# A change to a kernel

A Trainium2 kernel in raw Bass. Each change is traced through the code before it is run; then its result is given, and at the end why.

## The inputs

From the reference program:

~~~python
D_MODEL = 1024
BATCH = 1
SEQ = 256
DEPTH = 2
CHUNK = 64
Q_BLOCK = 128
N_MIXERS = 2
ATTN_HEADS = 8
ATTN_HEAD_DIM = D_MODEL // (2 * ATTN_HEADS)
ALIBI_MAX_BIAS = 8.0
MLSTM_INNER = 2 * D_MODEL
MLSTM_HEADS = 4
MLSTM_HEAD_DIM = MLSTM_INNER // MLSTM_HEADS
MLSTM_CONV = 4
QKV_BLOCK = 4
FFN_DENSE = ((8 * D_MODEL // 3 + 127) // 128) * 128
N_EXPERTS = 8
TOP_K = 2
FFN_EXPERT = 7 * D_MODEL // 2
N_ATTN_LAYERS = (DEPTH + 1) // 2
N_MLSTM_LAYERS = DEPTH // 2
NORM_EPS = 1e-6
kernel_name = 'hybrid_diffattn_mlstm_moe_trunk'
_drawn_inputs = setup_inputs
def setup_inputs(seed: int = 0) -> dict:
    key = jax.random.key(seed)
    ks = jax.random.split(key, 32)
    f32 = jnp.float32
    D, NA, NM = D_MODEL, N_ATTN_LAYERS, N_MLSTM_LAYERS
    DI, NH, DA = MLSTM_INNER, MLSTM_HEADS, ATTN_HEAD_DIM
    G = DI // QKV_BLOCK
    def nrm(k, shape, scale):
        return jax.random.normal(k, shape, f32) * scale
    b_gate = jnp.concatenate([nrm(ks[19], (NM, NH), 0.1),
                              jnp.linspace(3.0, 6.0, NH, dtype=f32)[None, :] + nrm(ks[20], (NM, NH), 0.1)], axis=-1)
    return {
        'x': nrm(ks[0], (BATCH, SEQ, D), 1.0),
        'c': nrm(ks[1], (BATCH, D), 1.0),
        'mod_w': nrm(ks[2], (DEPTH, D, 6 * D), D ** -0.5),
        'mod_b': nrm(ks[3], (DEPTH, 6 * D), 0.02),
        'norm_g': 1.0 + nrm(ks[4], (DEPTH, 4, D), 0.05),
        'attn_w_in': nrm(ks[5], (NA, D, 3 * D), D ** -0.5),
        'attn_w_out': nrm(ks[6], (NA, D, D), D ** -0.5),
        'attn_lambda': nrm(ks[7], (NA, 4, DA), 0.1),
        'attn_subln': 1.0 + nrm(ks[8], (NA, 2 * DA), 0.05),
        'ffn_w_gate': nrm(ks[9], (NA, D, FFN_DENSE), D ** -0.5),
        'ffn_w_up': nrm(ks[10], (NA, D, FFN_DENSE), D ** -0.5),
        'ffn_w_down': nrm(ks[11], (NA, FFN_DENSE, D), FFN_DENSE ** -0.5),
        'mlstm_w_in': nrm(ks[12], (NM, D, 2 * DI), D ** -0.5),
        'mlstm_conv_w': nrm(ks[13], (NM, MLSTM_CONV, DI), MLSTM_CONV ** -0.5),
        'mlstm_conv_b': nrm(ks[14], (NM, DI), 0.02),
        'mlstm_w_q': nrm(ks[15], (NM, G, QKV_BLOCK, QKV_BLOCK), QKV_BLOCK ** -0.5),
        'mlstm_w_k': nrm(ks[16], (NM, G, QKV_BLOCK, QKV_BLOCK), QKV_BLOCK ** -0.5),
        'mlstm_w_v': nrm(ks[17], (NM, G, QKV_BLOCK, QKV_BLOCK), QKV_BLOCK ** -0.5),
        'mlstm_w_gate': nrm(ks[18], (NM, 3 * DI, 2 * NH), (3 * DI) ** -0.5),
        'mlstm_b_gate': b_gate,
        'mlstm_skip': 1.0 + nrm(ks[21], (NM, DI), 0.05),
        'mlstm_norm': 1.0 + nrm(ks[22], (NM, DI), 0.05),
        'mlstm_w_out': nrm(ks[23], (NM, DI, D), DI ** -0.5),
        'moe_w_router': nrm(ks[24], (NM, D, N_EXPERTS), D ** -0.5),
        'moe_b_router': nrm(ks[25], (NM, N_EXPERTS), 0.01),
        'moe_w_gate': nrm(ks[26], (NM, N_EXPERTS, D, FFN_EXPERT), D ** -0.5),
        'moe_w_up': nrm(ks[27], (NM, N_EXPERTS, D, FFN_EXPERT), D ** -0.5),
        'moe_w_down': nrm(ks[28], (NM, N_EXPERTS, FFN_EXPERT, D), FFN_EXPERT ** -0.5),
    }
def setup_inputs(seed=0):
    import zlib
    import numpy as np
    out = dict(_drawn_inputs(seed))
    spreads = {}
    factors = {}
    for name, (base, spread) in spreads.items():
        noise = np.random.default_rng([zlib.crc32(name.encode()), seed]).standard_normal(out[name].shape)
        drawn = base * np.exp(spread * noise) if base else spread * noise
        out[name] = __import__('jax').numpy.asarray(drawn.astype(out[name].dtype))
    for name, factor in factors.items():
        out[name] = (out[name] * factor).astype(out[name].dtype)
    return out
~~~

## The kernel

This version passes the check below. Parts that the changes do not touch are left out, as marked.

~~~python
from collections import namedtuple
from contextlib import ExitStack
import concourse.bass as bass
from concourse import mybir
ALU = mybir.AluOpType
ACT = mybir.ActivationFunctionType
F32 = mybir.dt.float32
I32 = mybir.dt.int32
U32 = mybir.dt.uint32
AX_X = mybir.AxisListType.X
P = 128
D = 1024
KT = D // P
S = 256
TT = S // P
# ... lines 16 to 33 left out
SLOTS = 7
SLOT = 4096
WC = 512
DK = SLOT // D
DOWN_CHUNKS = [2, 2, 2, 4, 4, 4, 4]
UB = 4
# ... lines 40 to 59 left out
EC = 3 * FE // WC
assert NPRE % SLOTS == 0 and EC % SLOTS == 0
PRE_USES = NPRE // SLOTS
FILLS = {}
FILLS["attn"] = 1 + KT // 2
FILLS["ffn"] = FILLS["attn"] + 12 + 2 * HEADS + 2 + KT // 2 + KT // 2
FILLS["x_m"] = FILLS["ffn"] + FT + 2 + KT // 2
FILLS["qkv"] = FILLS["x_m"] + 8
FILLS["cell"] = FILLS["qkv"] + 2 * IT
FILLS["moe"] = FILLS["cell"] + 6 * MH + 2 + KT // 2 + 2
def fills_after_z(h):
    return FILLS["cell"] + (6 * h - 2 if h else 0) + 3
EJ = FE // WC
FIRST = E - 1
RANKS = [0] + [(i + 1) // 2 if i % 2 else E - i // 2 for i in range(1, E)]
STEP = WC // P
WIDTHS = [P // 2] + list(range(P, S + 1, 16))
COARSE = [P // 2, P, P + P // 2, S]
HALF = P // 2
# ... lines 79 to 84 stand in the diff
    plans = []
    for places in GROUPS:
        units = []
        for r in range(EJ):
            for i in range(len(places)):
                wide = i == 0
                units.append(Unit(i, r, wide, fill, STEP if wide else 1, turn, down, STEP if wide else 1))
                fill += units[-1].fills
                down += units[-1].downs
                turn += 0 if wide else 1
# ... lines 95 to 106 left out
CAPS = [[min(S, (2 * S // RANKS[p] + 15) // 16 * 16) for p in places] for places in GROUPS]
ANY_BASE = [0, len(GROUPS[0])]
# ... lines 109 to 117 left out
def trunk(nc, a, out):
    with ExitStack() as ctx:
        def sb(name, shape, dt=F32):
            return ctx.enter_context(nc.sbuf_tensor(name, shape, dt))
        def sem(name):
            return ctx.enter_context(nc.semaphore(name))
# ... lines 124 to 134 left out
        slot_iota = sb("slot_iota", [P, S])
# ... lines 136 to 188 left out
        at = [0]
        def area(n, first=None):
# ... lines 191 to 239 left out
        picked = sb("picked", [P, 2, 4, 6])
        xq = area(KT * 448, 2048).rearrange("p (k s) -> p k s", k=KT)
        ehw = area(STEP * S).rearrange("p (k s) -> p k s", k=STEP)
        hn = area(2 * WC).rearrange("p (b n) -> p b n", b=2)
        ehn = area(2 * STEP * HALF).rearrange("p (b k s) -> p b k s", b=2, k=STEP)
        ytw = area(KT * S)
        yn = area(3 * WC).rearrange("p (i n) -> p i n", i=3)
        scat_w = area(TT * S).rearrange("p (t s) -> p t s", t=TT)
        scat_n = area(3 * S).rearrange("p (i s) -> p i s", i=3)
# ... lines 249 to 260 left out
        selw_n = ytw[:, TT * S:TT * S + TT * 3 * P].rearrange("p (t i s) -> p t i s", t=TT, i=3)
        sel_g = scratch[:, 0:TT * 448].rearrange("p (t s) -> p t s", t=TT)
        ps = ctx.enter_context(nc.psum_tensor("ps", [P, 8, 512], F32))
# ... lines 264 to 281 left out
        u_full = sem("u_full")
# ... lines 283 to 315 left out
        gates_full = sem("gates_full")
# ... lines 317 to 344 left out
        filled = sem("filled")
        silued = sem("silued")
        mulled = sem("mulled")
        turned = sem("turned")
        copied = sem("copied")
        down_full = sem("down_full")
        added = sem("added")
# ... lines 352 to 355 left out
        group_added = sem("group_added")
# ... lines 357 to 364 left out
        any_weighed = sem("any_weighed")
        any_turned = sem("any_turned")
        any_scattered = sem("any_scattered")
        any_y = sem("any_y")
        any_copied = sem("any_copied")
        any_spread = sem("any_spread")
        any_summed = sem("any_summed")
        moe_done = sem("moe_done")
        def y_banks(t):
            return ps[:, 4 + 2 * t:6 + 2 * t].rearrange("p b n -> p (b n)")
        def z_in(h):
            return xm[:, MK * h:MK * (h + 1), PAD:PAD + S]
        def head_weights(h):
            k = k_in[:, MK * h:MK * (h + 1), :].rearrange("p k s -> p (k s)")
            return k[:, 0:384], k[:, 384:768]
        def weights(matrix, first, n):
# ... lines 381 to 386 left out
            if matrix in ("attn_out", "down", "mlstm_out"):
                return w.rearrange("(k p) n -> p k n", p=P)[:, first:first + n, :]
            return w.rearrange("(k p) n -> p k n", p=P)[:, :, first:first + n]
        def slot_up(s, n=WC):
# ... lines 391 to 393 left out
        order = {(m, f): i for i, (m, f, n, r) in enumerate(PLAN)}
        read_by = []
        n_mod = n_down = n_y = 0
        for m, f, n, r in PLAN:
            j = f // WC
# ... lines 399 to 466 left out
        def pool_program(pool):
# ... lines 468 to 497 left out
            pool.affine_select(out=block4[:], in_=block4[:], compare_op=ALU.is_ge, fill=0.0, base=3,
                               pattern=[[4, P // 4]], channel_multiplier=-1)
            pool.iota(slot_iota[:], pattern=[[1, S]], base=0, channel_multiplier=0,
# ... lines 501 to 505 left out
            def power(src, dst, width):
                pool.wait_ge(var_ready, powers.next())
                pool.tensor_tensor(dst, src, exponent[:, 0:width], ALU.pow).then_inc(rstd_ready, 1)
# ... lines 509 to 516 left out
            power(var16, rstd16, TT * HEADS)
            output_and_input_powers()
            output_and_input_powers()
            pool.wait_ge(u_free, FILLS["x_m"])
            pool.memset(xm[:, :, 0:PAD], 0.0).then_inc(consts, 1)
# ... lines 522 to 528 stand in the diff
                    block4[:].unsqueeze(1).unsqueeze(3).broadcast_to([P, 3, P // 4, 4]),
                    ALU.mult).then_inc(bd_ready, 1)
            for h in range(MH):
                power(var, rstd, TT)
            output_and_input_powers()
            for t in range(TT):
                tile_power(t)
        def act_program(act):
# ... lines 537 to 540 left out
            act.dma_start(lam_in[:], a["attn_lambda"][0].unsqueeze(0).broadcast_to([P, 4, DA])).then_inc(lam_loaded, 16)
# ... lines 542 to 566 left out
            act.dma_start(b_gates[:], a["mlstm_b_gate"].broadcast_to([P, 2 * MH])).then_inc(small_loaded, 16)
            act.dma_start(b_router[:], a["moe_b_router"].broadcast_to([P, E])).then_inc(small_loaded, 16)
            act.wait_ge(consts, 1)
            act.wait_ge(u_free, 1)
            act.activation(cond[:, :, 31], c_cols, ACT.Silu).then_inc(cond_ready, 1)
# ... lines 572 to 613 left out
            for ft in range(FT):
                act.wait_ge(u_full, u + ft + 1)
                act.activation(hid[:, ft, :], ps[:, (u + ft) % UB, 0:S], ACT.Silu).then_inc(silu_ready, 1)
# ... lines 617 to 625 left out
            for h in range(MH):
# ... lines 627 to 632 left out
                act.activation(z_in(h), z_in(h), ACT.Silu).then_inc(silu_ready, 1)
# ... lines 634 to 640 left out
            def expert(e, width):
# ... lines 642 to 645 left out
                if tiles == 1:
                    for j in range(EJ + 1):
                        if j < EJ:
# ... lines 649 to 651 left out
                            act.activation(hx[0:width, j % 2, 0:WC], ps[0:width, 2 * (j % 2)], ACT.Silu).then_inc(silu_moe, STEP)
                        if j:
                            m = j - 1
                            act.wait_ge(turn_full, step_count(e, m))
                            act.activation(eh[:, STEP * m:STEP * j, 0:width],
                                           ps[:, 6 + m % 2].rearrange("p (c s) -> p c s", c=STEP)[:, :, 0:width],
                                           ACT.Copy).then_inc(turn_free, STEP)
                else:
                    for ft in range(ET):
                        act.wait_ge(step_full, ft_count(e, ft))
                        act.activation(eh[:, ft, 0:width], ps[:, ft % UB, 0:width], ACT.Silu).then_inc(silu_moe, 1)
                    act.nop().then_inc(turn_free, ET)
                act.wait_ge(freed, e * EC + (SLOTS + EC))
                for st in range(tiles):
                    for n in range(tiles):
                        r = second_half(sw[st]) if n else slice(0, sw[st])
# ... lines 668 to 676 stand in the diff
                            act.wait_ge(filled, u.fill + ft + 1)
                            if ft == 0 and u.round:
                                last = units[n // EJ * (u.round - 1)]
                                act.wait_ge(down_full, last.down + last.downs)
                            act.activation(ehw[:, ft], ps[:, (u.fill + ft) % UB, 0:S], ACT.Silu).then_inc(silued, 1)
                    else:
# ... lines 683 to 695 stand in the diff
                        hidden(units[s])
                    if s == 0:
                        act.wait_ge(group_turned, g + 1)
                        act.activation(scat_w, ps[:, 4].rearrange("p (t s) -> p t s", t=TT), ACT.Copy)
                        narrow = len(GROUPS[g]) - 1
                        act.activation(scat_n[:, 0:2], ps[:, 5].rearrange("p (i s) -> p i s", i=2), ACT.Copy)\
                            .then_inc(group_scat, 1 if narrow > 2 else 2)
                        if narrow > 2:
                            act.activation(scat_n[:, 2], ps[:, 6, 0:S], ACT.Copy).then_inc(group_scat, 1)
                    if s and not units[s - 1].wide:
                        turned_hidden(units[s - 1])
                for st in range(TT):
                    act.wait_ge(y_turned, 4 * g + 2 * st + 1)
                    act.activation(yw[:, st, 0:512], ps[:, 2 * st], ACT.Copy).then_inc(yw_act, 1)
            def any_group(g):
                units = UNITS[g]
                for s, u in enumerate(units):
                    v = ANY_UNIT[g] + s
                    for ft in range(STEP):
                        act.wait_ge(any_full, STEP * v + ft + 1)
                        if ft == 0 and s >= 2:
                            act.wait_ge(any_down, STEP * (v - 1))
                        act.activation(eha[v % 2][:, ft], ps[:, ft, 0:S], ACT.Silu).then_inc(any_silu, 1)
                for i, cap in enumerate(CAPS[g]):
# ... lines 720 to 725 left out
                    for st in range(tiles):
                        for half in range(2):
                            ins = act.activation(any_yw[0:sw[st], st, half * 512:(half + 1) * 512], ps[0:sw[st], 2 * st + half],
                                                 ACT.Copy)
                    ins.then_inc(any_copied, 1)
            def groups(wide):
                for g in range(2):
# ... lines 733 to 739 stand in the diff
            for t in range(TT):
                act.activation(xn[:, t], y_sum[:, t], ACT.Square, accum_out=sq_sum[:, t:t + 1]).then_inc(sq_ready, 1)
        def shape_of(width):
            return (width + P - 1) // P, [min(width - t, P) for t in range(0, width, P)]
        def second_half(sw):
            return slice(P // 2, P // 2 + sw) if sw <= P // 2 else slice(0, sw)
        def down_banks(g, s):
            return (0, 1, 2, 3) if UNITS[g][s + 1].turn % 2 else (0, 1, 3, 2)
        def ft_count(e, ft):
            return e * ET + (2 + ft + 1)
        def step_count(e, j):
            return ft_count(e, STEP * j + STEP - 1)
        def by_width(eng, e, body, widths):
            n = eng.value_load(counts[0:1, e:e + 1] if isinstance(e, int) else counts[0:1, bass.ds(e, 1)],
                               min_val=0, max_val=S)
            def choose(wider):
                if len(wider) == 1:
                    body(e, wider[0])
                    return
                half = len(wider) // 2
                with eng.If(n > wider[half - 1]):
                    choose(wider[half:])
                    eng.nop()
                with eng.Else():
                    choose(wider[:half])
                    eng.nop()
            with eng.If(n > widths[0]):
                choose(widths[1:])
                eng.nop()
            with eng.Else():
                body(e, widths[0])
                eng.nop()
        def pe_program(pe):
            u = Count()
            reads = Count()
            def bank():
                n = u.next()
                if n > UB:
                    pe.wait_ge(u_free, n - UB)
# ... lines 779 to 816 left out
            def transposes(src, ready, before):
                fills = [bank() for _ in range(KT // 2)]
                for t in range(TT):
                    pe.wait_ge(ready, before + t + 1)
                    for i, b in enumerate(fills):
# ... lines 822 to 824 left out
                        if t == TT - 1:
                            ins.then_inc(u_full, 1)
            def transposes_x(n):
                transposes(xn, xn_ready, TT * n)
            def broadcast_gate(diagonals):
                pe.wait_ge(diag_ready, diagonals)
                for i in range(2):
                    b = bank()
                    pe.matmul(b, ones[:], scratch[:, i * 512:(i + 1) * 512], start=True, stop=True).then_inc(u_full, 1)
            def project(matrix, chunks, lhs, free):
                pe.wait_ge(t_free, free)
                last = chunks[-1][0] + chunks[-1][1] - 1
                for first, n in chunks:
# ... lines 838 to 847 left out
                    if matrix == "mlstm_out":
                        ins.then_inc(freed, SLOTS - len(chunks) + 1 if first == 0 else 1)
# ... lines 850 to 860 left out
            ins.then_inc(u_full, 1)
# ... lines 862 to 871 left out
            for j in range(6):
                i = chunk("attn_in", j * WC)
                w = slot_up(i % SLOTS)
                for g in range(2):
# ... lines 876 to 882 left out
                    ins.then_inc(u_full, 1)
# ... lines 884 to 891 left out
            def scores(h):
                for c in range(2):
# ... lines 894 to 896 left out
                    pe.matmul(b[:, P:3 * P], qT[r, h, P:2 * P], kT[r, h, :], start=True, stop=True).then_inc(u_full, 1)
            def turn(h):
# ... lines 899 to 930 left out
            for j in range(6):
                n = min(WC, FF - j * WC)
                ig, iu = chunk("gate", j * WC), chunk("up", j * WC)
                wg, wu = slot_up(ig % SLOTS, n), slot_up(iu % SLOTS, n)
                for c in range(n // P):
# ... lines 936 to 938 left out
                    ins.then_inc(u_full, 1)
# ... lines 940 to 945 left out
            first = 0
# ... lines 947 to 953 left out
            def mlstm_in(j):
                i = chunk("mlstm_in", j * WC)
                w = slot_up(i % SLOTS)
                for g in range(2):
# ... lines 958 to 960 left out
                    ins.then_inc(u_full, 1)
            for j in range(4):
                mlstm_in(j)
            def gate_products(t):
                pe.wait_ge(u_free, FILLS["qkv"] + 2 * (t + 1))
# ... lines 966 to 971 left out
                ins.then_inc(gates_full, 1)
            for t in range(IT):
# ... lines 974 to 980 left out
                pe.matmul(b[:, S + P:2 * S], xt[:, P:S], blocks[:, 2], start=True, stop=True).then_inc(u_full, 1)
                b = bank()
                pe.matmul(b[:, 0:S], blocks[:, 0], xc[:, t], start=True, stop=True)
                pe.matmul(b[:, S:2 * S], blocks[:, 1], xc[:, t], start=True, stop=True).then_inc(u_full, 1)
# ... lines 985 to 990 left out
            ins.then_inc(gates_full, 1)
# ... lines 992 to 998 left out
            def m_scores(h):
# ... lines 1000 to 1006 left out
                ins.then_inc(u_full, 1)
            def m_values(h, scored):
# ... lines 1009 to 1013 left out
                ins.then_inc(u_full, 1)
# ... lines 1015 to 1019 left out
            def m_turn(h):
                pe.wait_ge(hh_ready, h + 1)
                for g in range(2):
# ... lines 1023 to 1027 left out
                    ins.then_inc(u_full, 1)
# ... lines 1029 to 1057 left out
            def expert(e, width):
                tiles, sw = shape_of(width)
                wide = max(width, P)
# ... lines 1061 to 1077 left out
                def step(j):
# ... lines 1079 to 1082 left out
                    wg, wu = slot_up((2 * j) % SLOTS), slot_up((2 * j + 1) % SLOTS)
# ... lines 1084 to 1091 left out
                    ins.then_inc(step_full, STEP)
                def turn(j, chunks_read):
# ... lines 1094 to 1100 left out
                    ins.then_inc(turn_full, STEP)
                def hidden_tile(ft):
# ... lines 1103 to 1106 left out
                    if ft >= UB:
                        pe.wait_ge(hx_ready, ft_count(e, ft - UB))
# ... lines 1109 to 1136 left out
                if tiles == 1:
                    for j in range(EJ):
                        step(j)
                        if j:
                            turn(j - 1, 4 if j == 1 else 2)
                    pe.wait_ge(scat_ready, e + 1)
                    down(0)
                    turn(EJ - 1, 0)
# ... lines 1145 to 1156 left out
                        for st in range(tiles):
                            ins = pe.matmul(ps[:, 4 + 2 * t + n], scat[0:sw[st], st, t * P:(t + 1) * P],
                                            ye[0:sw[st], st, n * 512:(n + 1) * 512], start=(st == 0), stop=(st == tiles - 1))
                ins.then_inc(spread, 1)
            pe.wait_ge(u_free, u.n)
# ... lines 1162 to 1170 stand in the diff
                owed = [0]
                def arrived(s, part):
                    c = GROUP_CHUNK[g][(s, part)]
                    pe.wait_ge(landed[c % SLOTS], 16 * (PRE_USES + c // SLOTS + 1))
                    return slot_up(c % SLOTS) if part < 2 else slot_down(c % SLOTS)
                def free_owed(ins):
                    if owed[0]:
                        ins.then_inc(freed, owed[0])
                        owed[0] = 0
                def gather():
                    pe.wait_ge(group_sel, g + 1)
                    for k in range(KT):
                        if k >= UB:
                            pe.wait_ge(group_x, KT * g + k - UB + 1)
                        for t in range(TT):
                            ins = pe.matmul(ps[:, k % UB, 0:base + w], xn[:, t, k * P:(k + 1) * P], sel_g[:, t, 0:base + w],
                                            start=(t == 0), stop=(t == TT - 1))
                        ins.then_inc(group_gathered, 1)
                def turn_selections():
                    pe.wait_ge(group_selw, g + 1)
                    if g:
                        pe.wait_ge(group_added, g)
                    else:
                        pe.wait_ge(y_added, 2)
                    for st in range(TT):
                        for t in range(TT):
                            ins = pe.transpose(ps[:, 4, st * S + t * P:st * S + (t + 1) * P],
                                               selw_w[:, t, st * P:(st + 1) * P], ident[:])
                            if st == t == 0:
                                free_owed(ins)
                    for i in range(narrow):
                        for t in range(TT):
                            ins = pe.transpose(ps[:, 5 + i // 2, (i % 2) * S + t * P:(i % 2) * S + (t + 1) * P],
                                               selw_n[:, t, i], ident[:])
                    ins.then_inc(group_turned, 1)
                def step(s):
                    u = units[s]
                    wg, wu = arrived(s, 0), arrived(s, 1)
                    if u.wide:
                        for ft in range(STEP):
                            if u.fill + ft >= UB:
                                pe.wait_ge(mulled, u.fill + ft - UB + 1)
                            for half, ws in enumerate((wg, wu)):
                                dst = ps[:, (u.fill + ft) % UB, half * S:half * S + w]
                                for k in range(KT):
                                    if s == ft == half == 0:
                                        pe.wait_ge(group_x, KT * g + max(k, u.fill % UB + UB) + 1)
                                    ins = pe.matmul(dst, ws[:, k, ft * P:(ft + 1) * P], xq[:, k, base:base + w],
                                                    start=(k == 0), stop=(k == KT - 1))
# ... lines 1220 to 1225 stand in the diff
                            pe.wait_ge(mulled, u.fill - UB + 1)
                        for k in range(KT):
                            x_k = xq[:, k, HALF * i:HALF * (i + 1)]
                            ins = pe.matmul(ps[0:HALF, u.fill % UB], x_k, wg[:, k, :], start=(k == 0), stop=(k == KT - 1))
                            if k == 0:
                                free_owed(ins)
                            ins = pe.matmul(ps[HALF:P, u.fill % UB], x_k, wu[:, k, :], start=(k == 0), stop=(k == KT - 1))
                        ins.then_inc(filled, 1)
                    owed[0] += 2
                def turn(s):
                    u = units[s]
                    pe.wait_ge(mulled, u.fill + 1)
                    if u.turn >= 2:
                        pe.wait_ge(copied, u.turn - 1)
# ... lines 1240 to 1246 stand in the diff
                            free_owed(ins)
                    ins.then_inc(turned, 1)
                def down(s):
                    u = units[s]
                    wd = arrived(s, 2)
                    if u.down:
                        pe.wait_ge(added, u.down)
                    if u.wide:
                        pe.wait_ge(mulled, u.fill + u.fills)
                        for b in down_banks(g, s):
                            if b >= 2:
                                pe.wait_ge(copied, units[s + 1].turn + (1 if b == down_banks(g, s)[-1] else 0))
                            for half in range(2):
                                dt = 2 * b + half
                                for k in range(STEP):
                                    ins = pe.matmul(ps[:, 4 + b, half * S:half * S + w], wd[:, k, dt * P:(dt + 1) * P],
                                                    ehw[:, k, 0:w], start=(k == 0), stop=(k == STEP - 1))
# ... lines 1264 to 1269 stand in the diff
                            for half in range(2):
                                ins = pe.matmul(ps[half * HALF:(half + 1) * HALF, 4 + u.turn % 2], ehn[:, u.turn % 2, k],
                                                wd[:, k, half * 512:(half + 1) * 512], start=(k == 0), stop=(k == STEP - 1))
                                if k == half == 0:
                                    free_owed(ins)
                        ins.then_inc(down_full, 1)
                    owed[0] += 1
                def turn_wide_output():
                    pe.wait_ge(mulled, units[-1].fill + units[-1].fills)
                    last = units[n - 1 - narrow]
                    pe.wait_ge(added, last.down + last.downs)
                    for st in range(tiles):
                        for dt in range(KT):
                            b = 2 * st + dt // 4
                            ins = pe.transpose(ps[:, b, (dt % 4) * P:(dt % 4 + 1) * P],
                                               ytw[:, dt * S + st * P:dt * S + (st + 1) * P], ident[:])
                            if st == dt == 0:
                                free_owed(ins)
                            if dt % 4 == 3:
                                ins.then_inc(y_turned, 3 if tiles == 1 and dt == KT - 1 else 1)
                def spread_outputs():
# ... lines 1291 to 1300 stand in the diff
                        for half in range(2):
                            for st in range(tiles):
                                ins = pe.matmul(ps[:, 4 + 2 * t + half], scat_w[:, st, t * P:(t + 1) * P],
                                                yw[:, st, half * 512:(half + 1) * 512], start=False, stop=(st == tiles - 1))
                    ins.then_inc(group_spread, 1)
                gather()
                for s in range(n + 2):
# ... lines 1308 to 1311 left out
                    if 1 <= s <= n and not units[s - 1].wide:
                        turn(s - 1)
# ... lines 1314 to 1317 left out
            def any_group(g):
# ... lines 1319 to 1327 left out
                def free_owed(ins):
                    if owed[0]:
                        ins.then_inc(freed, owed[0])
                        owed[0] = 0
                def gather(i):
                    m = ANY_BASE[g] + i
                    pe.wait_ge(any_sel, m + 1)
                    for k in range(KT):
                        if KT * m + k >= UB:
                            pe.wait_ge(any_x, KT * m + k - UB + 1)
# ... lines 1338 to 1341 left out
                def step(s):
# ... lines 1343 to 1347 left out
                    for ft in range(STEP):
                        if s:
                            pe.wait_ge(any_hidden, STEP * (base + s - 1) + ft + 1)
# ... lines 1351 to 1358 left out
                def down(s):
                    w = CAPS[g][units[s].member]
                    wd = arrived(s, 2)
                    pe.wait_ge(any_hidden, STEP * (base + s + 1))
                    for b in range(UB):
                        if s:
                            pe.wait_ge(any_added, UB * (base + s - 1) + b + 1)
# ... lines 1366 to 1374 left out
                def spread_member(i):
# ... lines 1376 to 1387 left out
                    for st in range(tiles):
                        for dt in range(KT):
                            first = offset[i] + st * P
                            ins = pe.transpose(ps[0:sw[st], 2 * st + dt // 4, (dt % 4) * P:(dt % 4 + 1) * P],
                                               ya[:, dt, first:first + sw[st]], ident[:])
# ... lines 1393 to 1395 left out
                    for t in range(TT):
                        for half in range(2):
                            for st in range(tiles):
                                ins = pe.matmul(ps[:, 4 + 2 * t + half], any_scat[0:sw[st], st, t * P:(t + 1) * P],
                                                any_yw[0:sw[st], st, half * 512:(half + 1) * 512],
# ... lines 1401 to 1404 left out
                for s in range(n + 2):
                    if s < n:
                        step(s)
                    if s >= 2:
# ... lines 1409 to 1420 stand in the diff
            steps = Count()
            u = Count()
            powers = Count()
            xs = Count()
# ... lines 1425 to 1429 left out
            def full():
                n = u.next()
                dve.wait_ge(u_full, n)
                return ps[:, (n - 1) % UB]
            def mod_chunk(layer, j, n):
                i = order[(f"mod{layer}", j * WC)]
# ... lines 1436 to 1447 left out
            def modulation(n, first, last):
# ... lines 1449 to 1454 left out
                dve.tensor_tensor(c(modc), turned, c(mod_b), ALU.add).then_inc(t_free, 1)
# ... lines 1456 to 1458 left out
            def variance(t):
                dve.wait_ge(sq_ready, sums.next())
                dve.tensor_scalar(var[:, t:t + 1], sq_sum[:, t:t + 1], 1.0 / D, EPS, ALU.mult, ALU.add).then_inc(var_ready, 1)
# ... lines 1462 to 1479 left out
            def add_output(y, t, power, in_psum):
# ... lines 1481 to 1489 left out
                dve.tensor_tensor(x[:, t], x[:, t], scratch, ALU.add).then_inc(x_new, 1)
# ... lines 1491 to 1501 left out
            dve.tensor_reduce(lam_s, lam_in[:, 0:4:2], AX_X, ALU.add).then_inc(lam_ready, 1)
# ... lines 1503 to 1576 left out
            dve.tensor_scalar(var16, sq16, 1.0 / HD, EPS, ALU.mult, ALU.add).then_inc(var_ready, 1)
# ... lines 1578 to 1623 left out
            for t in range(IT):
                b = full()
                if t >= 2:
                    dve.wait_ge(gates_full, t - 1)
# ... lines 1628 to 1634 left out
            dve.wait_ge(u_full, u.n)
            dve.memset(gates_T, 0.0).then_inc(gates_T_clear, 1)
            dve.wait_ge(gates_T_clear, 1)
            dve.wait_ge(gates_full, IT)
# ... lines 1639 to 1642 left out
            dve.wait_ge(gates_full, IT + 1)
# ... lines 1644 to 1661 left out
            def exponents(h):
# ... lines 1663 to 1673 left out
                dve.tensor_tensor(m_sum, cumf[:, :, h], run_max, ALU.add).then_inc(rmax_ready, 1)
# ... lines 1675 to 1691 left out
            def outputs(h):
# ... lines 1693 to 1703 left out
                dve.tensor_scalar(var, mean_var[:, :, 1], EPS, None, ALU.add).then_inc(var_ready, 1)
# ... lines 1705 to 1792 left out
            def pick_group(g):
                for i, p in enumerate(GROUPS[g]):
                    which = dve.value_load(order_e[0:1, p:p + 1], min_val=0, max_val=E - 1)
                    ins = dve.tensor_copy(picked[:, g, i], per_e[:, bass.ds(which, 1), :].rearrange("p a n -> p (a n)"))
                ins.then_inc(group_picked, 1)
                dve.wait_ge(group_picked, g + 1)
            def select(e):
# ... lines 1800 to 1803 left out
                for t in range(TT):
                    dve.tensor_scalar(sel[:, t], slot_iota[:], cur[:, t:t + 1], cur[:, 2 + t:3 + t], ALU.is_equal, ALU.mult)
                    ins = dve.tensor_scalar(selw[:, t], slot_iota[:], cur[:, t:t + 1], cur[:, 4 + t:5 + t],
                                            ALU.is_equal, ALU.mult)
                ins.then_inc(sel_ready, 1)
            def select_group(g):
                pick_group(g)
                base = HALF * (len(GROUPS[g]) - 1)
                for t in range(TT):
                    for i in range(1, len(GROUPS[g])):
                        dve.tensor_scalar(sel_g[:, t, HALF * (i - 1):HALF * i], slot_iota[:, 0:HALF], picked[:, g, i, t:t + 1],
                                          picked[:, g, i, 2 + t:3 + t], ALU.is_equal, ALU.mult)
# ... lines 1816 to 1840 stand in the diff
                            dve.wait_ge(silued, u.fill + ft + 1)
                            dve.tensor_tensor(ehw[:, ft], ehw[:, ft], ps[:, (u.fill + ft) % UB, S:2 * S], ALU.mult)\
# ... lines 1843 to 1850 stand in the diff
                        last = units[s - members]
                        dve.wait_ge(added, last.down + last.downs)
                    elif u.wide:
# ... lines 1854 to 1864 stand in the diff
                    if s >= 2:
                        sums(s - 2)
                    if s == 4 and g == 0:
                        select_group(1)
# ... lines 1869 to 1872 left out
                if g:
                    dve.wait_ge(group_added, g)
                for t in range(TT):
                    for c in range(2):
                        r = slice(c * 512, (c + 1) * 512)
                        ins = dve.tensor_tensor(y_sum[:, t, r], y_sum[:, t, r], ps[:, 4 + 2 * t + c], ALU.add)
                return ins
            def any_group(g):
# ... lines 1881 to 1886 left out
                for i, w in enumerate(CAPS[g]):
# ... lines 1888 to 1892 left out
                    for k in range(KT):
                        dve.wait_ge(any_gathered, KT * m + k + 1)
                        dve.tensor_scalar(xa[:, k, offset[i]:offset[i] + w], ps[:, k % UB, 0:w], mul_c[:, 3, k:k + 1],
                                          modc[:, 1, 24 + k:25 + k], ALU.mult, ALU.add).then_inc(any_x, 1)
                def sums(s):
# ... lines 1898 to 1900 left out
                    if u.round:
                        dve.wait_ge(any_added, UB * (base + s - len(CAPS[g]) + 1))
                    for b in range(UB):
                        dve.wait_ge(any_down, UB * (base + s) + b + 1)
                        dst = y[:, 2 * b:2 * b + 2]
                        part = ps[:, 4 + b].rearrange("p (h s) -> p h s", h=2)[:, :, 0:CAPS[g][i]]
                        if u.round:
                            dve.tensor_tensor(dst, dst, part, ALU.add).then_inc(any_added, 1)
                        else:
                            dve.tensor_copy(dst, part).then_inc(any_added, 1)
# ... lines 1911 to 1935 left out
            def expert(e, width):
# ... lines 1937 to 1944 left out
                if tiles == 1:
                    for j in range(EJ):
                        dve.wait_ge(silu_moe, step_count(e, j))
                        dve.tensor_tensor(hx[0:width, j % 2, 0:WC], hx[0:width, j % 2, 0:WC],
                                          ps[second_half(width), 2 * (j % 2) + 1], ALU.mult).then_inc(hx_ready, STEP)
                else:
                    for ft in range(ET):
                        dve.wait_ge(silu_moe, ft_count(e, ft))
                        dve.tensor_tensor(eh[:, ft, 0:width], eh[:, ft, 0:width], ps[:, ft % UB, S:S + width],
# ... lines 1954 to 1956 left out
                if tiles == 1:
                    dve.wait_ge(freed, e * EC + (SLOTS + EC))
                    dve.tensor_copy(ye[0:width, 0, 512:1024], ps[second_half(width), 5]).then_inc(half_ready, 1)
# ... lines 1960 to 1963 left out
                for t in range(TT):
                    for c in range(2):
                        r = slice(c * 512, (c + 1) * 512)
                        ins = dve.tensor_tensor(y_sum[:, t, r], y_sum[:, t, r], ps[:, 4 + 2 * t + c], ALU.add)
                ins.then_inc(y_added, 1)
            select(0)
            def groups(wide):
                dve.wait_ge(y_added, 2)
                if wide:
                    any_group(0)
                    any_group(1)
# ... lines 1975 to 1982 stand in the diff
                variance(t)
            for t in range(TT):
                add_output(y_sum[:, t], t, powers.n - 1 + t, False)
        silu_moe = sem("silu_moe")
# ... lines 1987 to 2028 left out
~~~

## The check

Each version is built for the chip and then run in the instruction-level simulator with its race detector on. The run must end, and the outputs must be finite and agree with the reference within bounds. A version can fail by a data race, a semaphore race, a deadlock, NaN or inf, wrong values, a read of memory that it has not written, or a refusal by the build. The simulator fills memory that was never written with NaN and refuses most reads of bytes that still belong to an earlier tile.

## Change 1, to the kernel above

~~~diff
--- before.py
+++ after.py
@@ -79,6 +79,8 @@
 THIRD = RANKS.index(3)
 GROUPS = [[RANKS.index(r) for r in places] for places in ([1, 3, 5, 7], [2, 4, 6])]
 WIDE_WIDTHS = list(range(P, S + 1, 16))
+QUARTER = P // 4
+SLIM_FROM = [2, 1]
 Unit = namedtuple("Unit", "member round wide fill fills turn down downs")
 def plan_groups():
     fill = turn = down = 0
@@ -522,7 +524,7 @@
             pool.wait_ge(small_loaded, 16 * 2)
             for t in range(IT):
                 if t >= 2:
-                    pool.wait_ge(gates_full, t - 1)
+                    pool.wait_ge(u_full, FILLS["qkv"] + 2 * (t - 1))
                 pool.tensor_tensor(
                     bd[:, t % 2].rearrange("p m (g o) -> p m g o", o=4),
                     qkv_blocks[:, :, t, :].unsqueeze(2).broadcast_to([P, 3, P // 4, 4]),
@@ -668,9 +670,10 @@
                         src = ps[r, 4 + 2 * st + n]
                         ins = act.activation(ye[0:sw[st], st, n * 512:(n + 1) * 512], src, ACT.Copy)
                 ins.then_inc(ye_ready, 1)
-            def group(g):
+            def group(g, slim):
                 units = UNITS[g]
                 n = len(units)
+                columns = lambda u: S if slim and u.member >= SLIM_FROM[g] else WC
                 def hidden(u):
                     if u.wide:
                         for ft in range(STEP):
@@ -683,13 +686,15 @@
                         act.wait_ge(filled, u.fill + 1)
                         if u.turn >= 2:
                             act.wait_ge(turned, u.turn - 1)
-                        act.activation(hn[0:HALF, u.turn % 2], ps[0:HALF, u.fill % UB], ACT.Silu).then_inc(silued, 1)
+                        act.activation(hn[0:HALF, u.turn % 2, 0:columns(u)], ps[0:HALF, u.fill % UB, 0:columns(u)],
+                                       ACT.Silu).then_inc(silued, 1)
                 def turned_hidden(u):
                     act.wait_ge(turned, u.turn + 1)
                     earlier = [v for v in units if not v.wide and v.turn == u.turn - 2]
                     for v in earlier:
                         act.wait_ge(down_full, v.down + v.downs)
-                    act.activation(ehn[:, u.turn % 2].rearrange("p k s -> p (k s)"), ps[:, 6 + u.turn % 2, 0:STEP * HALF],
+                    size = columns(u) // 2
+                    act.activation(ehn[:, u.turn % 2].rearrange("p k s -> p (k s)")[:, 0:size], ps[:, 6 + u.turn % 2, 0:size],
                                    ACT.Copy).then_inc(copied, 1)
                 for s in range(n + 1):
                     if s < n:
@@ -733,7 +738,7 @@
                     if wide:
                         any_group(g)
                     else:
-                        group(g)
+                        by_width(act, GROUPS[g][SLIM_FROM[g]], lambda e, width: group(g, width <= QUARTER), [QUARTER, HALF])
             by_width(act, 0, expert, COARSE)
             by_width(act, THIRD, lambda e, width: groups(width > HALF), [HALF, S])
             act.wait_ge(moe_done, 1)
@@ -1162,9 +1167,10 @@
             pe.nop().then_inc(step_full, 2)
             pe.nop().then_inc(turn_full, 2)
             pe.wait_ge(counts_ready, 1)
-            def group(g, w):
+            def group(g, w, slim):
                 units = UNITS[g]
                 n = len(units)
+                is_slim = lambda u: slim and u.member >= SLIM_FROM[g]
                 narrow = len(GROUPS[g]) - 1
                 base = HALF * narrow
                 tiles, sw = shape_of(w)
@@ -1220,6 +1226,18 @@
                                     if ft == half == k == 0:
                                         free_owed(ins)
                             ins.then_inc(filled, 1)
+                    elif is_slim(u):
+                        first = HALF * (u.member - 1)
+                        if u.fill >= UB:
+                            pe.wait_ge(mulled, u.fill - UB + 1)
+                        for k in range(KT):
+                            for q in range(4):
+                                ins = pe.matmul(ps[QUARTER * q:QUARTER * (q + 1), u.fill % UB, 0:S],
+                                                xq[:, k, first:first + QUARTER], (wg, wu)[q // 2][:, k, q % 2 * S:(q % 2 + 1) * S],
+                                                start=(k == 0), stop=(k == KT - 1))
+                                if k == q == 0:
+                                    free_owed(ins)
+                        ins.then_inc(filled, 1)
                     else:
                         i = u.member - 1
                         if u.fill >= UB:
@@ -1240,7 +1258,7 @@
                     if s >= 2:
                         pe.wait_ge(added, units[s - 2].down + units[s - 2].downs)
                     pe.wait_ge(group_scat, 2 * (g + 1))
-                    for c in range(STEP):
+                    for c in range(STEP // 2 if is_slim(u) else STEP):
                         ins = pe.transpose(ps[:, 6 + u.turn % 2, c * HALF:(c + 1) * HALF],
                                            hn[0:HALF, u.turn % 2, c * P:(c + 1) * P], ident[0:HALF, 0:HALF])
                         if c == 0:
@@ -1264,6 +1282,17 @@
                                     if dt == k == 0:
                                         free_owed(ins)
                             ins.then_inc(down_full, 1)
+                    elif is_slim(u):
+                        pe.wait_ge(copied, u.turn + 1)
+                        for k in range(STEP):
+                            first = k % 2 * HALF + k // 2 * QUARTER
+                            for q in range(4):
+                                ins = pe.matmul(ps[QUARTER * q:QUARTER * (q + 1), 4 + u.turn % 2, 0:S],
+                                                ehn[:, u.turn % 2].rearrange("p k s -> p (k s)")[:, first:first + QUARTER],
+                                                wd[:, k, q * S:(q + 1) * S], start=(k == 0), stop=(k == STEP - 1))
+                                if k == q == 0:
+                                    free_owed(ins)
+                        ins.then_inc(down_full, 1)
                     else:
                         pe.wait_ge(copied, u.turn + 1)
                         for k in range(STEP):
@@ -1291,10 +1320,16 @@
                     pe.wait_ge(added, units[-1].down + units[-1].downs)
                     for t in range(TT):
                         for i in range(narrow):
-                            for half in range(2):
-                                r = slice(half * HALF, (half + 1) * HALF)
-                                pe.matmul(ps[:, 4 + 2 * t + half], scat_n[r, i, t * P:(t + 1) * P], yn[r, i],
-                                          start=(i == 0), stop=False)
+                            if slim and i + 1 >= SLIM_FROM[g]:
+                                for q in range(4):
+                                    r = slice(q * QUARTER, (q + 1) * QUARTER)
+                                    pe.matmul(ps[:, 4 + 2 * t + q // 2, q % 2 * S:(q % 2 + 1) * S],
+                                              scat_n[r, i, t * P:(t + 1) * P], yn[r, i, 0:S], start=(i == 0), stop=False)
+                            else:
+                                for half in range(2):
+                                    r = slice(half * HALF, (half + 1) * HALF)
+                                    pe.matmul(ps[:, 4 + 2 * t + half], scat_n[r, i, t * P:(t + 1) * P], yn[r, i],
+                                              start=(i == 0), stop=False)
                     pe.wait_ge(yw_act, 2 * (g + 1))
                     pe.wait_ge(yw_dve, 2 * (g + 1))
                     for t in range(TT):
@@ -1409,12 +1444,14 @@
                         down(s - 2)
                 for i in range(len(CAPS[g])):
                     spread_member(i)
+            def by_wide(g, slim):
+                by_width(pe, GROUPS[g][0], lambda e, width: group(g, width, slim), WIDE_WIDTHS)
             def groups(wide):
                 for g in range(2):
                     if wide:
                         any_group(g)
                     else:
-                        by_width(pe, GROUPS[g][0], lambda e, width: group(g, width), WIDE_WIDTHS)
+                        by_width(pe, GROUPS[g][SLIM_FROM[g]], lambda e, width: by_wide(g, width <= QUARTER), [QUARTER, HALF])
             by_width(pe, 0, expert, WIDTHS)
             by_width(pe, THIRD, lambda e, width: groups(width > HALF), [HALF, S])
         def dve_program(dve):
@@ -1816,25 +1853,27 @@
                     ins = dve.tensor_scalar(sel_g[:, t, base:base + S], slot_iota[:], picked[:, g, 0, t:t + 1],
                                             picked[:, g, 0, 2 + t:3 + t], ALU.is_equal, ALU.mult)
                 ins.then_inc(group_sel, 1)
-            def weigh_group(g):
+            def weigh_group(g, slim):
                 for t in range(TT):
                     for i in range(1, len(GROUPS[g])):
-                        dve.tensor_scalar(selw_n[:, t, i - 1].rearrange("p (c s) -> p c s", c=2),
-                                          slot_iota[:, 0:HALF].unsqueeze(1).broadcast_to([P, 2, HALF]), picked[:, g, i, t:t + 1],
-                                          picked[:, g, i, 4 + t:5 + t], ALU.is_equal, ALU.mult)
+                        copies = 4 if slim and i >= SLIM_FROM[g] else 2
+                        dve.tensor_scalar(selw_n[:, t, i - 1].rearrange("p (c s) -> p c s", c=copies),
+                                          slot_iota[:, 0:P // copies].unsqueeze(1).broadcast_to([P, copies, P // copies]),
+                                          picked[:, g, i, t:t + 1], picked[:, g, i, 4 + t:5 + t], ALU.is_equal, ALU.mult)
                     ins = dve.tensor_scalar(selw_w[:, t], slot_iota[:], picked[:, g, 0, t:t + 1],
                                             picked[:, g, 0, 4 + t:5 + t], ALU.is_equal, ALU.mult)
                 ins.then_inc(group_selw, 1)
-            def group(g):
+            def group(g, slim):
                 units = UNITS[g]
                 n = len(units)
+                columns = lambda u: S if slim and u.member >= SLIM_FROM[g] else WC
                 members = len(GROUPS[g])
                 cols = HALF * (members - 1) + S
                 for k in range(KT):
                     dve.wait_ge(group_gathered, KT * g + k + 1)
                     dve.tensor_scalar(xq[:, k, 0:cols], ps[:, k % UB, 0:cols], mul_c[:, 3, k:k + 1], modc[:, 1, 24 + k:25 + k],
                                       ALU.mult, ALU.add).then_inc(group_x, 1)
-                weigh_group(g)
+                weigh_group(g, slim)
                 def products(u):
                     if u.wide:
                         for ft in range(STEP):
@@ -1843,8 +1882,8 @@
                                 .then_inc(mulled, 1)
                     else:
                         dve.wait_ge(silued, u.fill + 1)
-                        h = hn[0:HALF, u.turn % 2]
-                        dve.tensor_tensor(h, h, ps[HALF:P, u.fill % UB], ALU.mult).then_inc(mulled, 1)
+                        h = hn[0:HALF, u.turn % 2, 0:columns(u)]
+                        dve.tensor_tensor(h, h, ps[HALF:P, u.fill % UB, 0:columns(u)], ALU.mult).then_inc(mulled, 1)
                 def sums(s):
                     u = units[s]
                     if u.round:
@@ -1854,11 +1893,12 @@
                         dve.wait_ge(group_turned, g + 1)
                     for i, b in enumerate(down_banks(g, s) if u.wide else [u.turn % 2]):
                         dve.wait_ge(down_full, u.down + i + 1)
-                        y = ytw[:, b * 512:(b + 1) * 512] if u.wide else yn[:, u.member - 1]
+                        y = ytw[:, b * 512:(b + 1) * 512] if u.wide else yn[:, u.member - 1, 0:columns(u)]
+                        part = ps[:, 4 + b] if u.wide else ps[:, 4 + b, 0:columns(u)]
                         if u.round:
-                            dve.tensor_tensor(y, y, ps[:, 4 + b], ALU.add).then_inc(added, 1)
+                            dve.tensor_tensor(y, y, part, ALU.add).then_inc(added, 1)
                         else:
-                            dve.tensor_copy(y, ps[:, 4 + b]).then_inc(added, 1)
+                            dve.tensor_copy(y, part).then_inc(added, 1)
                 for s in range(n + 2):
                     if s < n:
                         products(units[s])
@@ -1975,8 +2015,9 @@
                     dve.wait_ge(any_summed, ANY_BASE[1] + len(CAPS[1]))
                     dve.nop().then_inc(moe_done, 1)
                 else:
-                    group(0).then_inc(group_added, 1)
-                    group(1).then_inc(moe_done, 1)
+                    for g, done in enumerate((group_added, moe_done)):
+                        by_width(dve, GROUPS[g][SLIM_FROM[g]], lambda e, width: group(g, width <= QUARTER).then_inc(done, 1),
+                                 [QUARTER, HALF])
             by_width(dve, 0, expert, COARSE)
             by_width(dve, THIRD, lambda e, width: groups(width > HALF), [HALF, S])
             for t in range(TT):
~~~

### Trace

1. The diff, hunk by hunk.
 - Constants: `QUARTER = 32`, `SLIM_FROM = [2, 1]`.
 - Pool: the reuse wait for `bd[:, t % 2]` moves from `gates_full` to `u_full`.
 - ACT: `group(g, slim)`; `hn`, its PSUM source and the `ehn` copy shrink to `columns(u)` and `columns(u) // 2`. `by_width` on `GROUPS[g][SLIM_FROM[g]]` picks `slim`.
 - PE: slim `step` (four 32-partition outputs in bank `u.fill % UB`), slim `turn` (2 transposes into bank 6 or 7), slim `down` (four quadrants of bank 4 or 5), slim spread (K=32 into banks 4 to 7), nested `by_width`.
 - DVE: `weigh_group` with 4 copies; `products` and `sums` narrowed; `by_width` around both groups.

2. Pool wait. Is `bd[:, 0]` still read when t=2 overwrites it? The wait is `u_full >= FILLS["qkv"] + 2`. `FILLS["qkv"] = FILLS["x_m"] + 8` counts the fills before the qkv loop (four `mlstm_in`, two fills each). Iteration 0 makes two fills; the second increments on `pe.matmul(b[:, S:2 * S], blocks[:, 1], xc[:, t], ...)`, the last printed read of `blocks` in it. The Trainium skill states that matmuls complete in program order, so at +2 all of iteration 0's reads are over. For t=15 the wait is +28, the end of iteration 13. In the printed lines only PE increments `u_full`. The new wait covers the reads.

3. Branch choice. With E=8, `RANKS = [0,1,7,2,6,3,5,4]`, so `GROUPS` = [[1,5,6,2],[3,7,4]]. `GROUPS[0][2]` is place 6 (rank 5) and `GROUPS[1][1]` is place 7 (rank 4). With ranks ordered by load, a count of at most 32 there also bounds rank 7 in group 0 and rank 6 in group 1. `by_width` with `[32, 64]` calls the body with 32 when n<=32 and 64 otherwise. PE, ACT and DVE test the same count cell, so they agree. The DVE lambda uses `done` and is called at once, so its late binding is harmless. `owed` is local to each emitted body.

4. Slim step. Output q is `ps[32q:32(q+1), fill % 4, 0:256]`, with M=32 and N=256 fp32 (1 KiB). Start partitions 0, 32, 64 and 96 are legal column tiles. q=0,1 hold gate columns 0:256 and 256:512; q=2,3 hold up. All four groups are open together in one bank with `start=(k == 0)`. Does one start clear another? The zero region is bank × written quadrants, and each q owns one quadrant, so no. ACT reads partitions 0:64, columns 0:256; DVE multiplies by `ps[HALF:P, ..., 0:256]`. Every byte read was written, and gate meets the matching up columns. `filled` rises on the q=3, k=7 matmul, the last in order.

5. Slim turn and down. Transposes c=0,1 take `hn[0:64, ., 128c:128c+128]` to columns 64c:64c+64. Column 64c+32h+s then holds feature 256h+128c+p of token s. Down uses `first = k % 2 * HALF + k // 2 * QUARTER`: k=0→0, 1→64, 2→32, 3→96, which are features 0, 128, 256, 384 of the chunk. This matches `wd[:, k]`. ACT copies `size` = 128 columns, and the highest column read is 127. For a non-slim unit `size` is 256 = STEP*HALF, as before. The outputs are four separate quadrants of bank `4 + u.turn % 2`, starting at k=0; step 4's quadrant argument closes it. `sums` reads all 128 partitions, columns 0:256, all written. Counts of `turned`, `copied`, `down_full`, `added` and `freed` per unit are unchanged.

6. Selections. `copies = 4` writes `selw_n[:, t, i-1]` as four runs of 32, a full 128 columns. After the transpose, `scat_n[32q+s, i, :]` is slot s for each q, the row that `yn[32q+s, i, 0:256]` needs. Slots 32 and up are empty when the count is at most 32. Index arithmetic holds.

7. Slim spread, group 0. narrow=3. For i=0, `i + 1 = 1 < 2`, so the old branch runs: each bank gets one full 512-column matmul with `start=True`. For i=1,2 the slim branch has start=False. All 512 columns have their bits set, so both accumulate. Values are right.

8. Slim spread, group 1. narrow=2 and `SLIM_FROM[1] = 1`, so i=0 is slim: `i + 1 = 1 >= 1`. Does `start=(i == 0)` stay correct with two q per bank? Take t=0, bank 4:
 - i=0, q=0: columns 0:256, start=True. Bits of bank 4 are cleared on all four quadrants (M=128), then set on 0:256.
 - i=0, q=1: `q // 2 = 0`, bank 4 again, columns 256:512, start=True. The Trainium skill's PSUM page says such a matmul clears the bits of the whole 2 KiB bank over the quadrants written, data kept. Bits on 0:256 are now clear; 256:512 are set.
 - i=1, q=0: columns 0:256, start=False, bits clear: it overwrites. Member 1's contribution is lost there and the bits are set again.
 - i=1, q=1: columns 256:512, bits set: it adds correctly.
 - `scat_w` with start=False adds onto both halves.
 Banks 5, 6 and 7 (q=2,3 and t=1) repeat this. Output columns 0:256 and 512:768 miss the rank-4 expert for every token it serves. No instruction between the two starts restores the bits, and DVE adds the bank to `y_sum` as it stands.

9. Does group 1 take the slim branch? It needs a non-wide routing (rank 3 at most 64) and a rank-4 count of at most 32. The counts come from the drawn inputs and cannot be computed here. The router sees a modulation shift shared by all tokens, so an uneven load is plausible, and the per-group threshold looks chosen so that ranks 4 to 7 fall under it. If the rank-4 count were 0, or the branch not taken, the loss would be invisible.

10. Another hazard in the spread: q=0 (rows 0:32) and q=1 (rows 32:64) are back-to-back matmuls from different row tiles into one bank and the same quadrants. The skill says that different row tiles may not access one bank at the same time and that the chip reports a collision. The old halves went to different banks. Both writers are on TensorE's one queue, so whether the race detector models this is open. It cannot be ruled out as a bank conflict, but it is less certain than step 8.

11. Other orderings. The spread waits on `added` for the last unit, `yw_act` and `yw_dve` as before. `scat_n` is read after `yw_act`, which ACT raises after its `scat_n` copies in its own program. `pick_group` and `select_group(1)` are emitted in both variants, one executed. No cycle appears.

12. Weighing. Steps 2 to 7 hold. Step 8 follows from the zero-region rule once group 1 runs slim: one expert's contribution overwritten on half the columns. Step 10 is a possible bank conflict in the same lines. The forecast is wrong values, with the remaining chance on the branch not being taken.

Verdict before the run: it gives wrong values (chance of passing: 13 in 100).

### Result

The version failed with a data race.

~~~text
PsumBankConflict: PSUM bank conflict (core 0): PE WRITE(ps) and the earlier PE WRITE(ps) both use PSUM bank 4, partitions 0-31, and nothing orders them: the earlier instruction is PE instruction #3429 and engine PE is only synchronized with PE instructions through #3410. PSUM collision: two Tensor Engine matmuls from different row tiles (stationary operands at SBUF partitions 0 and 32, tiling mode 32x128) write the same PSUM bank quadrant (partitions 0-127 and 0-127) without ordering. The PE array runs different row tiles of one tiling mode concurrently; on trn2 this is NRT error 1004 (PSUM_COLLISION) at 4 or more fp32 columns per matmul and silently wrong sums at 1-2 columns.
Prior Instruction I-38516 :  PE Matmult out=[dt.float32@ps_set+2048:[[4096, 128], [1, 256]]] in=[dt.float32@arena_set+10752:[[17712, 32], [1, 256]], dt.float32@arena_set+12544:[[17712, 32], [1, 128]]] start_tensor_calc=False stop_tensor_calc=False tile_size=(32, 128) tile_position=(0, 0) 
Current Instruction I-38517 :  PE Matmult out=[dt.float32@ps_set+2304:[[4096, 128], [1, 256]]] in=[dt.float32@arena_set+577536:[[17712, 32], [1, 256]], dt.float32@arena_set+579328:[[17712, 32], [1, 128]]] start_tensor_calc=False stop_tensor_calc=False tile_size=(32, 128) tile_position=(32, 0) 
~~~

## Trying a fix

Step 10 found it: instructions I-38516 and I-38517 are the `q=0` and `q=1` spread matmuls, row tiles 0 and 32, both in bank 4. The repair orders odd `q` behind completed even `q` and drops the second start, which step 8 shows erasing group 1's partial sums.

~~~diff
--- before.py
+++ after.py
@@ -373,4 +373,5 @@
         any_summed = sem("any_summed")
         moe_done = sem("moe_done")
+        slim_spread = [sem("slim_spread0"), sem("slim_spread1")]
         def y_banks(t):
             return ps[:, 4 + 2 * t:6 + 2 * t].rearrange("p b n -> p (b n)")
@@ -1319,16 +1320,22 @@
                 def spread_outputs():
                     pe.wait_ge(added, units[-1].down + units[-1].downs)
-                    for t in range(TT):
-                        for i in range(narrow):
-                            if slim and i + 1 >= SLIM_FROM[g]:
-                                for q in range(4):
-                                    r = slice(q * QUARTER, (q + 1) * QUARTER)
-                                    pe.matmul(ps[:, 4 + 2 * t + q // 2, q % 2 * S:(q % 2 + 1) * S],
-                                              scat_n[r, i, t * P:(t + 1) * P], yn[r, i, 0:S], start=(i == 0), stop=False)
-                            else:
-                                for half in range(2):
-                                    r = slice(half * HALF, (half + 1) * HALF)
-                                    pe.matmul(ps[:, 4 + 2 * t + half], scat_n[r, i, t * P:(t + 1) * P], yn[r, i],
-                                              start=(i == 0), stop=False)
+                    for parity in range(2 if slim else 1):
+                        if parity:
+                            pe.wait_ge(slim_spread[g], 1)
+                        for t in range(TT):
+                            for i in range(narrow):
+                                if slim and i + 1 >= SLIM_FROM[g]:
+                                    for q in (parity, parity + 2):
+                                        r = slice(q * QUARTER, (q + 1) * QUARTER)
+                                        ins = pe.matmul(ps[:, 4 + 2 * t + q // 2, parity * S:(parity + 1) * S],
+                                                        scat_n[r, i, t * P:(t + 1) * P], yn[r, i, 0:S],
+                                                        start=(i == 0 and parity == 0), stop=False)
+                                elif parity == 0:
+                                    for half in range(2):
+                                        r = slice(half * HALF, (half + 1) * HALF)
+                                        pe.matmul(ps[:, 4 + 2 * t + half], scat_n[r, i, t * P:(t + 1) * P], yn[r, i],
+                                                  start=(i == 0), stop=False)
+                        if slim and parity == 0:
+                            ins.then_inc(slim_spread[g], 1)
                     pe.wait_ge(yw_act, 2 * (g + 1))
                     pe.wait_ge(yw_dve, 2 * (g + 1))
~~~

Each pass now gives every bank one row tile: 0 or 64, then 32 or 96 after the wait. Matmuls complete in order, so the last one's increment covers its pass. In group 1 the even start leaves bits of columns 256:512 clear, so the odd `i=0` overwrites and later members add. Each semaphore rises once and is waited on for 1, whichever branch group 0 took. The remaining risks are the semaphore total and an unseen fault after this spread. Chance of passing: 83 in 100.

The patched version passed the check.

The patch cures the fault: the check passes with the odd `q` matmuls behind the even ones, though nothing was run on a chip. "Each semaphore rises once" is false: `slim_spread[g]` rises only where group `g` runs slim. The changed start flag was not tested alone, and no run shows that group 1 ran slim.

## Why change 1 failed

The rule is on the Trainium skill's PSUM page: two row tiles of one tiling mode may not write the same bank and quadrant at once, even in disjoint columns. Before the change, the two 64-row halves went to separate banks through `4 + 2 * t + half`. Both matmuls of the message have start false, which points to group 0, i=1, since group 1 would meet a start=True pair first. The failing version would harm a chip too: with 256 fp32 columns per matmul, this collision is error 1004 there.

The trace in hindsight. Step 10 had the true pair and rule, but left open "whether the race detector models this", and step 12 ranked it second. The Trainium skill states this collision as measured, and no wait stands between the `q` matmuls. The conflict is therefore certain wherever the slim branch runs.

Step 7 closed group 0 with "Values are right" after looking only at `has_written` bits. Group 0 runs before group 1, so its i=1 quarters meet the fault first. Step 7's conclusion, which step 12 counts among those that hold, is therefore incomplete. Step 12 forecast wrong values from step 8, on the condition that group 1 runs slim; no run shows that condition met, and the first run ended on the conflict.

Step 8's second fault is sound by the zero-region rule, but no run showed it. The patched version lacks it: `start=(i == 0 and parity == 0)` starts no bank twice within one group's spread.

Step 11 is wrong that `scat_n` is read after `yw_act`. The narrow matmuls precede that wait, and `pe.wait_ge(group_scat, 2 * (g + 1))` in `turn` protects them.

To carry over. When a change splits a matmul's contraction rows into smaller tiles, list the row tile and bank of each neighbouring PE write. Two row tiles of one tiling mode in one bank and quadrant need a completion wait or an explicit drain between them even with disjoint columns, and bank sharing also calls for a recount of the start flags.
